# A change to a kernel

A Trainium2 kernel in raw Bass. Each change is traced through the code before it is run; then its result is given, and at the end why.

## The inputs

From the reference program:

~~~python
D_MODEL = 1024
BATCH = 1
SEQ = 512
DEPTH = 2
RMS_EPS = 1e-6
SSD_D_INNER = D_MODEL
SSD_HEAD_DIM = 64
SSD_HEADS = SSD_D_INNER // SSD_HEAD_DIM
SSD_GROUPS = 2
SSD_HEADS_PER_GROUP = SSD_HEADS // SSD_GROUPS
SSD_STATE = 128
SSD_CONV = 4
SSD_CONV_DIM = SSD_D_INNER + 2 * SSD_GROUPS * SSD_STATE
SSD_CHUNK = 128
SSD_NORM_EPS = 1e-5
RET_HEADS = 4
RET_QK_DIM = D_MODEL // 2
RET_V_DIM = D_MODEL
RET_QK_HEAD = RET_QK_DIM // RET_HEADS
RET_V_HEAD = RET_V_DIM // RET_HEADS
RET_CHUNK = 128
ROPE_BASE = 10000.0
IN_WIDTHS = (SSD_D_INNER, SSD_CONV_DIM, SSD_HEADS, RET_QK_DIM, RET_QK_DIM, RET_V_DIM, RET_V_DIM)
IN_PROJ_DIM = SSD_D_INNER + SSD_CONV_DIM + SSD_HEADS + 2 * RET_QK_DIM + 2 * RET_V_DIM
MIX_WIDTH = SSD_D_INNER + RET_V_DIM
RWKV_HEAD = 64
RWKV_HEADS = D_MODEL // RWKV_HEAD
RWKV_DECAY_LORA = 64
RWKV_A_LORA = 64
RWKV_GATE_LORA = 160
RWKV_LN_EPS = 64e-5
MOE_GROUPS = 4
MOE_EXPERTS_PER_GROUP = 4
MOE_EXPERTS = MOE_GROUPS * MOE_EXPERTS_PER_GROUP
~~~

The reference program's inputs, by name, type and shape:

~~~text
x: float32 [1, 512, 1024]
norm_mix_w: float32 [2, 1024]
norm_ffn_w: float32 [2, 1024]
norm_final_w: float32 [1024]
w_in_e: float32 [1, 1024, 5648]
ssd_conv_w: float32 [1, 4, 1536]
ssd_conv_b: float32 [1, 1536]
ssd_dt_bias: float32 [1, 16]
ssd_a_log: float32 [1, 16]
ssd_d: float32 [1, 16]
ssd_norm_w: float32 [1, 1024]
w_out_e: float32 [1, 2048, 1024]
rw_mu: float32 [1, 6, 1024]
rw_wr: float32 [1, 1024, 1024]
rw_wk: float32 [1, 1024, 1024]
rw_wv: float32 [1, 1024, 1024]
rw_wo: float32 [1, 1024, 1024]
rw_w0: float32 [1, 1024]
rw_w1: float32 [1, 1024, 64]
rw_w2: float32 [1, 64, 1024]
rw_a0: float32 [1, 1024]
rw_a1: float32 [1, 1024, 64]
rw_a2: float32 [1, 64, 1024]
rw_g1: float32 [1, 1024, 160]
rw_g2: float32 [1, 160, 1024]
rw_kk: float32 [1, 1024]
rw_ka: float32 [1, 1024]
rw_rk: float32 [1, 16, 64]
rw_lnx_w: float32 [1, 1024]
rw_lnx_b: float32 [1, 1024]
moe_wg: float32 [2, 1024, 4]
moe_bg: float32 [2, 4]
moe_we: float32 [2, 1024, 16]
moe_be: float32 [2, 16]
moe_w1: float32 [2, 16, 1024, 512]
moe_w3: float32 [2, 16, 1024, 512]
moe_w2: float32 [2, 16, 512, 1024]
~~~

## The kernel

This version passes the check below. Parts that the changes do not touch are left out, as marked.

~~~python
# ... lines 1 to 4 stand in the diff
ALU = mybir.AluOpType
ACT = mybir.ActivationFunctionType
F32 = mybir.dt.float32
I32 = mybir.dt.int32
U32 = mybir.dt.uint32
AX = mybir.AxisListType
P = 128
SEQ, D = 512, 1024
NT = SEQ // P
KD = D // P
HALF = 512
DEPTH = 2
RMS_EPS = 1e-6
S_HEADS, S_HD, S_GROUPS, S_N, S_CONV = 16, 64, 2, 128, 4
S_HPG = S_HEADS // S_GROUPS
XBC_BLOCKS = (D + 2 * S_GROUPS * S_N) // P
XPAD = SEQ + S_CONV - 1
R_HEADS, R_QK, R_V = 4, 128, 256
MOV = 4
# ... lines 24 to 26 left out
GROUPS, EPG = 4, 4
# ... lines 28 to 31 left out
UNIT_LISTS = 2 * EXPERTS + 1
# ... lines 33 to 41 left out
ROUTED = GROUPS + EXPERTS
PADDED = 3 * EPG - 2
# ... lines 44 to 53 left out
PAIRS = ((("x", 0), ("x", HALF)), (("q", 0), ("k", 0)), (("v", 0), ("v", HALF)), (("z", 0), ("z", HALF)), (("g", 0), ("g", HALF)))
# ... lines 55 to 66 left out
def shape_constants():
# ... lines 68 to 70 left out
    upto = (i[:, None] <= i[None, :])
    before = (i[:, None] < i[None, :])
    after = (i[:, None] > i[None, :])
# ... lines 74 to 84 left out
    common = np.concatenate([ident, upto, before, after, same_half, half_sel, visit, np.ones((P, P)), fold, slot_of, row_of, iota16, np.tile(head, (P, 1)), more, expert_step, row_half, -2 * visit - 1], 1).astype(f)
# ... lines 86 to 96 left out
C_IDENT, C_UPTO, C_BEFORE, C_AFTER, C_SAME = (P * n for n in range(5))
# ... lines 98 to 110 left out
L0_RET = 0
L0_QDEC = R_HEADS * P
# ... lines 113 to 118 left out
        self.engine, self.sem, self.n = engine, sem, 0
# ... lines 120 to 136 left out
    def semaphore(self, name):
        self.phase_semaphores.append(self.nc.alloc_semaphore(name))
        return self.phase_semaphores[-1]
# ... lines 140 to 143 left out
def wide(ap, *shape):
    return ap.to_broadcast(list(shape))
# ... lines 146 to 157 left out
class Norm:
    def __init__(self, t, tag, w_col, xn, ut, ms, banks, used=(None,) * NT, ffn=False):
        self.t, self.w_col, self.xn, self.ut, self.ms, self.banks, self.used = t, w_col, xn, ut, ms, banks, used
        self.s_ms, self.s_root, self.s_inv = (t.semaphore(f"{tag}_{n}") for n in ("ms", "root", "inverse"))
# ... lines 162 to 167 left out
    def root(self, act, m):
        act.wait_ge(self.s_ms, m + 1)
        self.t.nc.scalar.activation(self.ms[:, m:m + 1], self.ms[:, m:m + 1], ACT.Sqrt, bias=self.t.eps[:, 0:1]).then_inc(self.s_root, 1)
    def squares(self, act, m, ready, count):
        act.wait_ge(ready, count)
        self.t.nc.scalar.activation(self.xn[:, m, :], self.t.h[:, m, :], ACT.Square, accum_out=self.ms[:, m:m + 1]).then_inc(self.s_ms, 1)
# ... lines 174 to 176 left out
    def inverse(self, dve, m):
        dve.wait_ge(self.s_root, m + 1)
        self.t.nc.vector.reciprocal(self.ms[:, m:m + 1], self.ms[:, m:m + 1]).then_inc(self.s_inv, 1)
    def scale(self, act, m):
        act.wait_ge(self.s_inv, m + 1)
        self.t.nc.scalar.activation(self.xn[:, m, :], self.t.h[:, m, :], ACT.Copy, scale=self.ms[:, m:m + 1]).then_inc(self.s_xn, 1)
# ... lines 183 to 230 left out
class Combine:
    PAIRS = ((0, 1), (3, 4), (5, 6), (7, 2))
    def __init__(self, t, layer, rows):
        self.t, self.rows = t, rows
        sem = lambda n: t.semaphore(f"combine{layer}_{n}")
        self.s_row = [sem(f"row{i}") for i in range(2 * NT)]
        self.s_mask, self.s_masked, self.s_spread, self.s_turned, self.s_kept, self.s_part, self.s_add = (
            sem(n) for n in ("mask", "masked", "spread", "turned", "kept", "last_part", "added"))
# ... lines 239 to 273 left out
        ch.add(nc.vector.scalar_tensor_tensor(out=self.rel[0], in0=self.gone, scalar=float(FAR), in1=self.pos[:, :, :], op0=ALU.mult, op1=ALU.add))
# ... lines 275 to 326 left out
    def done(self, m):
        return 2 * NT + 2 * m + 2
class CombinedNorm:
    def __init__(self, t, c, tag, w_col, xn, ut, layer, rows, w_next):
        self.t, self.w_next = t, w_next.rearrange("(k p) n -> p k n", p=P)
        ms = c.enter_context(t.nc.sbuf_tensor(f"{tag}_ms", [P, NT], F32))
        self.norm = Norm(t, tag, w_col, xn, ut, ms, Combine.PAIRS)
# ... lines 334 to 339 left out
    def vector(self, dve):
        for m in range(NT):
            self.rows.add(dve, m)
            if m:
                self.norm.inverse(dve, m - 1)
        self.norm.inverse(dve, NT - 1)
        for m in range(NT):
            self.norm.evacuate(dve, m)
    def scalar(self, act):
        for m in range(NT):
            self.norm.squares(act, m, self.rows.s_add, self.rows.done(m))
            self.norm.root_of_sum(act, m)
            if m:
                self.norm.scale(act, m - 1)
        self.norm.scale(act, NT - 1)
    def tensor(self, pe):
        for m in range(NT):
            self.norm.transposes(pe, m)
class FirstNorm:
    LOADS = ("w0", "narrow", "w1", "rows", "w2", "layer0", "w3")
    HELD = {"w0": 1, "narrow": NT - 1}
    def __init__(self, t, c, a, xn, ut):
        self.t, self.a = t, a
        ms = c.enter_context(t.nc.sbuf_tensor("mix0_ms", [P, NT], F32))
        self.norm = Norm(t, "mix0", t.col("mix0"), xn, ut, ms, [(2 * m, 2 * m + 1) for m in range(NT)])
        self.root_table = c.enter_context(t.nc.sbuf_tensor("mix0_root_table", [P, 1], F32))
        self.s_eps = t.semaphore("eps_set")
    def sync(self, sp):
# ... lines 368 to 371 left out
        for what in self.LOADS:
# ... lines 373 to 380 left out
            else:
                slot = int(what[1])
                kh, c0 = ((0, 2 * HALF), (1, 2 * HALF), (0, 0), (0, HALF))[slot]
                sp.dma_start(t.ring[slot // 2][:, slot % 2 * HK:(slot % 2 + 1) * HK, :], win[:, kh * HK:(kh + 1) * HK, X0 + c0:X0 + c0 + HALF]
                             ).then_inc(t.s_win[slot], 16)
    def scalar(self, act):
        t, a, norm = self.t, self.a, self.norm
        act.dma_start(t.common[:, :], a["common"]).then_inc(t.s_const, 16)
        act.dma_start(t.cols[:, :], a["cols"]).then_inc(t.s_const, 16)
        act.wait_ge(self.s_eps, 3)
        t.nc.scalar.activation(self.root_table[:, :], t.eps[:, 0:1], ACT.Sqrt)
        for m in range(NT):
            norm.root(act, m)
            norm.scale(act, m)
    def vector(self, dve):
        t, norm = self.t, self.norm
        for i, eps in enumerate((RMS_EPS, 1e-5, LN_EPS)):
            t.nc.vector.memset(t.eps[:, i:i + 1], eps).then_inc(self.s_eps, 1)
        for m in range(NT):
            dve.wait_ge(t.s_x[m], 16)
            norm.mean_square(dve, m)
            norm.inverse(dve, m)
            if m == 2:
                dve.wait_ge(t.s_const, 2 * 16)
                norm.evacuate(dve, 0)
        for m in range(1, NT):
            norm.evacuate(dve, m)
        dve.wait_ge(norm.s_ev, 2 * NT)
    def tensor(self, pe):
        pe.wait_ge(self.t.s_const, 2 * 16)
        for m in range(NT):
            self.norm.transposes(pe, m)
        pe.wait_ge(self.norm.s_ev, 2 * NT)
def in_proj_phase(t, a, xn, xs, ut, s2, s3, s4, parts, xbc, xc, z, g, v, q, k, dt, bt, qr, kr, qt, kt, kd, tmp, a_dt, cum, ecum, ea):
# ... lines 415 to 453 left out
    def result(p, c, half):
        i, j = int(c[0]) - 1, int(c[1]) - 1
        kind, c0 = PAIRS[p][j]
# ... lines 457 to 465 left out
    with ExitStack() as c:
# ... lines 467 to 482 left out
        begin = FirstNorm(t, c, a, xn, ut)
        block = c.enter_context(nc.Block())
        @block.sync
        def _(sp):
            begin.sync(sp)
            def load(p, part):
                i, j = int(part[0]) - 1, int(part[1]) - 1
                kind, c0 = PAIRS[p][j]
# ... lines 491 to 686 left out
        def _(pool):
            for p in range(len(PAIRS)):
                part = {n: slots[slot] for n, slot in place[p].items()}
                def landed(n):
                    pool.wait_ge(t.s_win[place[p][n]], loaded[(p, n)])
                landed("11")
                landed("12")
                nc.gpsimd.tensor_tensor(part["12"], part["12"], part["11"], ALU.subtract).then_inc(s_t, 1)
                landed("22")
                pool.wait_ge(s_t, 4 * p + 1)
                pool.wait_ge(s_pe, made[("prod", p, "P3", 1)])
                nc.gpsimd.tensor_tensor(part["22"], part["22"], part["12"], ALU.subtract).then_inc(s_t, 1)
                pool.wait_ge(s_t, 4 * p + 2)
                pool.wait_ge(s_pe, made[("prod", p, "P1", 1)])
                nc.gpsimd.tensor_tensor(part["11"], part["22"], part["11"], ALU.subtract).then_inc(s_t, 1)
                landed("21")
                pool.wait_ge(s_pe, made[("prod", p, "P2", 1)])
                nc.gpsimd.tensor_tensor(part["21"], part["21"], part["22"], ALU.subtract).then_inc(s_t, 1)
            nc.gpsimd.memset(t.zero[:, :], 0.0)
        @block.vector
        def _(dve):
# ... lines 708 to 720 left out
            def conv(b):
                ch.link(nc.vector.tensor_scalar(xc[:, b, :], xbc[:, b, 0:SEQ], cw[:, b:b + 1], cb[:, b:b + 1],
                                                ALU.mult, ALU.add))
                for j in range(1, S_CONV):
                    w = cw[:, j * XBC_BLOCKS + b:j * XBC_BLOCKS + b + 1]
                    ins = nc.vector.scalar_tensor_tensor(out=xc[:, b, :], in0=xbc[:, b, j:j + SEQ], scalar=w,
# ... lines 727 to 729 left out
                    else:
                        ins.then_inc(s_conv, 1)
# ... lines 732 to 777 left out
            for h in range(R_HEADS):
                hs = slice(h * R_QK, (h + 1) * R_QK)
# ... lines 780 to 783 left out
def rope(nc, chain, t, dst, src, tmp, s_done):
# ... lines 785 to 789 left out
    for m in range(NT):
        c = wide(cos[:, m, :].unsqueeze(1), P, R_HEADS, h)
        s = wide(sin[:, m, :].unsqueeze(1), P, R_HEADS, h)
        x1, x2, y1, y2 = s4[:, m, :, 0:h], s4[:, m, :, h:], d4[:, m, :, 0:h], d4[:, m, :, h:]
        chain.add(nc.vector.tensor_tensor(y1, x1, c, ALU.mult))
        chain.add(nc.vector.tensor_tensor(tmp[:, 0, m], x2, s, ALU.mult))
        chain.add(nc.vector.tensor_tensor(y2, x1, s, ALU.mult))
        chain.add(nc.vector.tensor_tensor(tmp[:, 1, m], x2, c, ALU.mult))
    chain.wait()
    for m in range(NT):
# ... lines 800 to 930 stand in the diff
    LAST = [(prod, half) for prod in ("P1", "P5", "P3", "P2", "P6") for half in range(2)] + [("P7", 0), ("P4", 0), ("P7", 1), ("P4", 1)]
    SOURCES = 2
    TURNED = (6, 7)
    GOES_TO = {"P1": "11", "P5": "22", "P3": "12", "P2": "11", "P6": "12", "P7": "22", "P4": "21"}
    def __init__(self, t, c, a, y, yr, mt, early_sums, late_sums, first):
        self.t, self.y, self.yr, self.mt, self.first = t, y, yr, mt, first
        self.w = a["w_out_e"][0].rearrange("(j k p) n -> j p k n", p=P, k=KD)
        sem = lambda n: t.semaphore(f"wout_{n}")
        self.s_yr, self.s_yr_ev, self.s_scaled, self.s_tr, self.s_ev = sem("yr_turned"), sem("yr_kept"), sem("ssd_scaled"), sem("turned"), sem("kept")
        self.s_pe, self.s_add, self.s_t, self.s_left = sem("product"), sem("added"), sem("weight_sums"), sem("token_sums")
        self.norm = ffn_norm(t, c, 0, [(2 * (m % 2), 2 * (m % 2) + 1) for m in range(NT)], (None, None, 0, 1))
# ... lines 942 to 990 left out
    def product(self, pe, p, prod, half, waits):
        t, nc = self.t, self.t.nc
        a_bank, c_bank, b_bank = self.banks(p, half)
        bank = {"P5": c_bank, "P3": c_bank, "P2": b_bank}.get(prod, a_bank)
# ... lines 995 to 998 left out
        if (p, prod) == (0, "P5"):
            waits["scores"](pe)
# ... lines 1001 to 1018 left out
        t, norm = self.t, self.norm
# ... lines 1020 to 1047 left out
    def scalar(self, act):
        t, norm = self.t, self.norm
        for n in range(KD):
            act.wait_ge(self.s_tr, n + 1)
            t.nc.scalar.activation(self.mt[:, n, :], t.bank[self.TURNED[n % 2]][:, :], ACT.Copy, scale=t.col("ssdn")[:, n:n + 1]).then_inc(self.s_ev, 1)
        for m in range(NT - 1):
            norm.root(act, m)
            norm.scale(act, m)
        norm.squares(act, NT - 1, self.s_add, len(self.added))
        norm.root_of_sum(act, NT - 1)
        norm.copy_parts(act, 0, NT - 1)
        norm.copy_parts(act, NT - 1, NT)
    def token_sums(self, engine, p):
# ... lines 1061 to 1064 left out
        engine.wait_ge(self.s_left, 4 * p + 1)
        owner.tensor_tensor(late_low, late_low, late_high, ALU.add).then_inc(self.s_left, 1)
        engine.wait_ge(self.s_left, 4 * p + 2)
        owner.tensor_tensor(left["P6"], late_low, early_low, ALU.subtract).then_inc(self.s_left, 1)
        engine.wait_ge(self.s_left, 4 * p + 3)
# ... lines 1070 to 1093 left out
        bank = {"P5": c_bank, "P3": c_bank, "P2": b_bank}.get(prod, a_bank)
        i, j = (int(n) - 1 for n in self.GOES_TO[prod])
        dve.wait_ge(self.s_pe, self.made[(p, prod, half)])
        before = {"P2": (p, "P1", half), "P6": (p, "P3", half), "P7": (p, "P5", half)}.get(prod)
# ... lines 1098 to 1107 left out
    def vector(self, dve):
        t, norm = self.t, self.norm
        def squares(m, last):
            dve.wait_ge(self.s_add, self.added[last])
            norm.mean_square(dve, m)
# ... lines 1113 to 1117 left out
        for prod, half in self.LAST:
            self.add(dve, 1, prod, half)
            if prod == "P6":
                squares(half, (1, "P6", half))
                norm.inverse(dve, half)
            if (prod, half) == ("P4", 0):
                squares(2, (1, "P4", 0))
                norm.inverse(dve, 2)
                norm.evacuate(dve, 0)
        for m in range(1, NT):
# ... lines 1128 to 1134 stand in the diff
    nh = NT * S_HEADS
    with ExitStack() as c:
        s_seg = t.semaphore("ssd_segments")
        s_e = t.semaphore("ssd_decays")
        s_cb = t.semaphore("ssd_scores")
        s_cbm = t.semaphore("ssd_scores_masked")
        s_mov = t.semaphore("ssd_steps_spread")
# ... lines 1142 to 1145 left out
        s_y = t.semaphore("ssd_y")
        s_h = t.semaphore("ssd_state")
        s_t = t.semaphore("ssd_y_read")
        s_dve = t.semaphore("ssd_dve")
        s_pool = t.semaphore("ssd_pool")
        s_skip = t.semaphore("ssd_skip")
# ... lines 1152 to 1161 stand in the diff
            def front(u):
                m, gr = steps[u]
                if u >= MOV:
                    pe.wait_ge(s_mov, S_HPG * (u - MOV + 1))
                for i in range(2):
                    if u:
                        pe.wait_ge(s_e, 2 * (u - 1) + i + 1)
                    nc.tensor.matmul(t.bank[i][:, :], t.common[:, C_AFTER:C_AFTER + P], mov[:, u % MOV, i * HALF:(i + 1) * HALF],
                                     start=True, stop=True).then_inc(s_seg, 1)
                if u:
                    pe.wait_ge(s_cbm, u)
# ... lines 1173 to 1179 stand in the diff
                    front(u + 1)
                out.turn_retention(pe, u)
                pe.wait_ge(s_m, u + 1)
# ... lines 1183 to 1185 left out
                for h in range(S_HPG):
                    mm = nc.tensor.matmul(t.bank[5 + u % 2][:, h * S_HD:(h + 1) * S_HD], e[:, u % 2, h, :],
                                          xdt[:, u % 2, h * S_HD:(h + 1) * S_HD], start=True, stop=True)
                if m + 1 < NT:
                    if u:
                        pe.wait_ge(s_h, u)
                    mm = nc.tensor.matmul(t.bank[7][:, :], bt[:, m, gr * P:(gr + 1) * P], xde[:, u % 2, :], start=True, stop=True)
                if m:
                    pe.wait_ge(s_h, u - 1)
                    pe.wait_ge(s_t, u)
                    mm = nc.tensor.matmul(t.bank[3][:, :], xc[:, KD + S_GROUPS + gr, ms], state[:, gr, :], start=True, stop=True)
                mm.then_inc(s_y, 1)
            out.tensor(pe, {"y": lambda pe: pe.wait_ge(s_t, len(steps) - 1), "scores": lambda pe: pe.wait_ge(s_t, len(steps)),
# ... lines 1199 to 1204 stand in the diff
                nc.scalar.activation(y1[:, u % 2, :], y[:, m, gr * w:(gr + 1) * w], ACT.Square, accum_out=ss[:, u:u + 1]).then_inc(s_ms, 1)
            for u, (m, gr) in enumerate(steps):
                if u >= 2:
                    act.wait_ge(s_y, u - 1)
# ... lines 1209 to 1211 left out
                if u + MOV < len(steps):
                    for h in range(S_HPG):
                        col = (u + MOV) * S_HPG + h
                        nc.scalar.activation(mov[:, u % MOV, h * P:(h + 1) * P], t.common[:, C_UPTO:C_UPTO + P], ACT.Copy,
                                             scale=a_dt[:, col:col + 1]).then_inc(s_mov, 1)
# ... lines 1217 to 1219 left out
            for u in range(len(steps) - 2, len(steps)):
                squares(act, u)
            act.wait_ge(s_ms, len(steps))
            nc.scalar.activation(ss[:, :], ss[:, :], ACT.Sqrt, bias=t.eps[:, 1:2], scale=1.0 / w).then_inc(s_rs, 1)
            act.wait_ge(s_rs, 2)
            for u, (m, gr) in enumerate(steps):
                if u % 2:
                    gs = slice(gr * w, (gr + 1) * w)
                    nc.scalar.activation(y[:, m, gs], y[:, m, gs], ACT.Copy, scale=ss[:, u:u + 1]).then_inc(out.s_scaled, 1)
# ... lines 1229 to 1234 stand in the diff
                x = xs[:, m, gr * w:(gr + 1) * w].rearrange("p (h d) -> p h d", h=S_HPG)
                xd = xdt[:, u % 2, :].rearrange("p (h d) -> p h d", h=S_HPG)
                xe = xde[:, u % 2, :].rearrange("p (h d) -> p h d", h=S_HPG)
                if u >= 2:
                    pool.wait_ge(s_y, u - 1)
                dts = dt[:, m, gr * S_HPG:(gr + 1) * S_HPG]
                ch.link(nc.gpsimd.tensor_tensor(xd, x, wide(dts.unsqueeze(2), P, S_HPG, S_HD), ALU.mult))
                nc.gpsimd.tensor_tensor(xe, xd, wide(ecum[:, 2 * nh + c0:2 * nh + c0 + S_HPG].unsqueeze(2), P, S_HPG, S_HD),
                                        ALU.mult).then_inc(s_x, 1)
                if 0 < m < NT - 1:
                    pool.wait_ge(s_h, u - 1)
                    nc.gpsimd.tensor_tensor(decayed[:, gr, :].rearrange("p (h d) -> p h d", h=S_HPG),
                                            state[:, gr, :].rearrange("p (h d) -> p h d", h=S_HPG),
                                            wide(ecum[:, nh + c0:nh + c0 + S_HPG].unsqueeze(2), P, S_HPG, S_HD), ALU.mult).then_inc(s_dec, 1)
                nc.gpsimd.tensor_tensor(x, x, wide(t.row("dskip")[:, gr * S_HPG:(gr + 1) * S_HPG].unsqueeze(2), P, S_HPG, S_HD),
                                        ALU.mult).then_inc(s_skip, 1)
# ... lines 1251 to 1256 stand in the diff
                c0 = m * S_HEADS + gr * S_HPG
                gs = slice(gr * w, (gr + 1) * w)
                yy = y1[:, u % 2, :]
                dve.wait_ge(s_skip, u + 1)
                dve.wait_ge(s_y, u + 1)
                if u >= 2:
                    dve.wait_ge(s_ms, u - 1)
                if m + 1 < NT:
                    if m:
                        dve.wait_ge(s_dec, u - 1)
                        nc.vector.tensor_tensor(state[:, gr, :], decayed[:, gr, :], t.bank[7][:, :], ALU.add).then_inc(s_h, 1)
                    else:
                        nc.vector.tensor_copy(state[:, gr, :], t.bank[7][:, :]).then_inc(s_h, 1)
# ... lines 1270 to 1275 left out
                else:
                    nc.vector.tensor_tensor(yy, xs[:, m, gs], t.bank[5 + u % 2][:, :], ALU.add).then_inc(s_t, 1)
                dve.wait_ge(s_t, u + 1)
                nc.vector.tensor_tensor(y[:, m, gs], yy, z[:, m, gs], ALU.mult).then_inc(s_gate, 1)
            for u in range(len(steps)):
# ... lines 1281 to 1283 left out
                nc.vector.tensor_tensor(cbm[:, u % 2, :], t.bank[2][:, 0:P], t.common[:, C_UPTO:C_UPTO + P], ALU.mult).then_inc(s_cbm, 1)
                dve.wait_ge(s_cbm, u + 1)
                dve.wait_ge(s_e, 2 * (u + 1))
                nc.vector.tensor_tensor(e[:, u % 2], e[:, u % 2], wide(cbm[:, u % 2, :].unsqueeze(1), P, S_HPG, P), ALU.mult).then_inc(s_m, 1)
# ... lines 1288 to 1292 left out
            dve.wait_ge(s_rs, 1)
            nc.vector.reciprocal(ss[:, :], ss[:, :]).then_inc(s_rs, 1)
            dve.wait_ge(s_rs, 2)
            for u, (m, gr) in enumerate(steps):
                if u % 2 == 0:
                    gs = slice(gr * w, (gr + 1) * w)
                    nc.vector.tensor_scalar(y[:, m, gs], y[:, m, gs], ss[:, u:u + 1], None, ALU.mult).then_inc(out.s_scaled, 1)
# ... lines 1300 to 1308 left out
def ffn_norm(t, c, layer, banks, used):
    A = views(t, AT_FFN, [("ut", (KD, SEQ)), ("xn", (NT, D)), ("padded", (NT * ROUTED // EPG * PADDED,)), ("parts", (SEQ,))])
# ... lines 1311 to 1313 left out
def moe(t, a, layer, first, ending):
# ... lines 1315 to 1321 left out
    A = views(t, AT_FFN, [("ut", (KD, SEQ)), ("xn", (NT, D))])
# ... lines 1323 to 1327 left out
    ut, bank = A["ut"], t.bank
# ... lines 1329 to 1331 left out
    with ExitStack() as c:
        sem = lambda n: t.semaphore(f"moe{layer}_{n}")
        s_exp, s_route, s_pick, s_prefix, s_rank = (sem(n) for n in ("exp", "route", "picked", "prefixes", "ranked"))
        s_meta, s_inv, s_free, s_gates = sem("meta"), sem("inverse"), sem("x_free"), sem("gates_done")
# ... lines 1336 to 1344 left out
        s_half, s_y, s_ye, s_st = sem("w2_used"), sem("y"), sem("y_evacuated"), sem("y_stored")
# ... lines 1346 to 1362 left out
        begin, incl = (sb(n, [P, UNIT_LISTS]) for n in ("begin", "incl"))
# ... lines 1364 to 1383 left out
        after = ending(t, c)
        ending_rows = after.rows
        ending_rows.bind(A["ut"], pos, n_all, views(t, AT_ROWS, [("turned", (4, SEQ))])["turned"], b["y"], b["y2"])
        block = c.enter_context(nc.Block())
        halves = t.xrows.rearrange("r (h n) -> (r h) n", h=2)
        large_rows, small_rows = t.xg[0:REGION, :], t.xg[REGION:REGION + MAX_VISITS * SMALL, :]
        before, ones = t.common[:, C_BEFORE:C_BEFORE + P], t.common[:, C_ONES:C_ONES + P]
# ... lines 1391 to 1594 left out
        def _(dve):
# ... lines 1596 to 1608 left out
            bias = t.row(f"mb{layer}").rearrange("p (g e) -> p g e", e=EPG)
# ... lines 1610 to 1847 left out
def rwkv_proj_phase(t, a, ut, xj, sg, lora, weights, sigma, ag, r, k, v, g, kkn, sq, root, tmp, keep, u):
    nc = t.nc
    R, DOWN, UP, G1, K0_, V0_, G2 = (0, 1, 2, 3, 4, 6, 7, 8), 5, 9, 25, 27, 35, 43
# ... lines 1851 to 1859 left out
    up = weights[:, KD * P:KD * P + D]
    gate_down = weights[:, KD * P + D:].rearrange("p (k n) -> p k n", k=KD)
    gate_up = t.ring[0].rearrange("p k n -> p (k n)")[:, 0:2 * D]
    with ExitStack() as c:
        sem = lambda n: t.semaphore(f"rw_{n}")
# ... lines 1865 to 1872 left out
        block = c.enter_context(nc.Block())
# ... lines 1874 to 1876 left out
        def _(sp):
            def half_of(name, half, slot):
                sp.dma_start(t.ring[slot][:, :, :], a[name][0].rearrange("(k p) n -> p k n", p=P)[:, :, half * HALF:(half + 1) * HALF]
                             ).then_inc(s_w[slot], 16)
            sp.dma_start(weights[:, 0:2 * D], a["rw_lora"][0]).then_inc(s_lora, 16)
            sp.dma_start(weights[:, 2 * D:4 * D], a["rw_lora"][1]).then_inc(s_gate, 16)
            for name, half, slot, done in (("rw_wk", 0, 0, R[3] + 1), ("rw_wk", 1, 1, R[7] + 1), ("rw_wv", 0, 0, K0_ + 4), ("rw_wv", 1, 1, K0_ + 8)):
                sp.wait_ge(s_pe, done)
                half_of(name, half, slot)
            sp.wait_ge(s_pe, V0_ + 4)
            sp.dma_start(gate_up, a["rw_g2"]).then_inc(s_w[0], 16)
# ... lines 1888 to 2073 left out
                nc.vector.tensor_scalar(keep["up"], flat(keep["mid"]), LOG_DECAY, None, ALU.mult).then_inc(s_d, 1)
# ... lines 2075 to 2121 left out
        def _(pool):
            ch = Chain(pool, s_pool)
            for b in range(KD):
                pt, pinv = tmp["pt"][:, b % 2, :, 1:], tmp["pinv"][:, b % 2].rearrange("p m n -> p (m n)")
                by_chunk = r[:, b, :].rearrange("p (m n) -> p m n", m=NT)
                pool.wait_ge(s_p, EXPS * (b + 1))
                pool.wait_ge(s_rk, b + 1)
                nc.gpsimd.tensor_tensor(by_chunk, by_chunk, pt, ALU.mult).then_inc(s_out, 1)
                ch.link(nc.gpsimd.tensor_tensor(ag[:, b, :], ag[:, b, :], kkn[:, b, :], ALU.mult))
                nc.gpsimd.tensor_tensor(ag[:, b, :], ag[:, b, :], pinv, ALU.mult).then_inc(s_out, 1)
# ... lines 2132 to 2176 left out
        self.s_step, self.s_c, self.s_sq, self.s_var, self.s_rt, self.s_bv, self.s_y = (
            t.semaphore(f"{tag}_{n}") for n in ("norm", "centred", "squares", "var", "root", "bonus_v", "y_done"))
# ... lines 2179 to 2200 left out
    def scale(self, m):
        nc = self.t.nc
        self.dve.wait_ge(self.s_rt, self.begun(m) + 1)
        self.ch.link(nc.vector.reciprocal(self.var[:, m, :], self.var[:, m, :]))
        self.ch.link(nc.vector.tensor_tensor(self.heads(self.y[:, m, :]), self.heads(self.y[:, m, :]), self.per_head(self.var[:, m, :]), ALU.mult))
# ... lines 2206 to 2214 left out
    def squares(self, pool, m):
        nc, n = self.t.nc, self.begun(m)
        pool.wait_ge(self.s_c, n + 1)
        if n:
            pool.wait_ge(self.s_var, n)
        nc.gpsimd.tensor_tensor(self.sq, self.y[:, m, :], self.y[:, m, :], ALU.mult).then_inc(self.s_sq, 1)
        bonus = self.keep["bonus"][:, m * W_HEADS:(m + 1) * W_HEADS]
        nc.gpsimd.tensor_tensor(self.heads(self.v[:, m, :]), self.heads(self.v[:, m, :]), self.per_head(bonus), ALU.mult).then_inc(self.s_bv, 1)
def rwkv_scan_phase(t, a, sigma, ag, r, k, v, g, btok, ktok, u, state, keep, wo_ring, s_w):
# ... lines 2224 to 2239 left out
    with ExitStack() as c:
        sem = lambda n: t.semaphore(f"scan_{n}")
# ... lines 2242 to 2247 left out
        s_sc, s_sc_e, s_rhs, s_rhs_e, s_sa, s_sa_e = (sem(n) for n in ("scores", "scores_masked", "rhs", "rhs_evacuated", "sa", "sa_evacuated"))
        s_up, s_up_e, s_y, s_y_e, s_st = (sem(n) for n in ("update", "update_added", "y", "y_evacuated", "state"))
        block = c.enter_context(nc.Block())
# ... lines 2251 to 2263 left out
        def _(sp):
            wo = a["rw_wo"][0].rearrange("(k p) n -> p k n", p=P)
            sp.wait_ge(s_x6, 4)
            sp.wait_ge(s_set, 24)
            for i, name in enumerate(("lnw", "lnb")):
                sp.dma_start(u[name], wide(a["lnx"][i:i + 1, :], P, D)).then_inc(s_ln, 16)
            sp.wait_ge(s_up, 2 * (NT - 1))
            sp.dma_start(wo_ring[0], wo[:, :, 0:HALF]).then_inc(s_w[0], 16)
            sp.wait_ge(s_sc, 3 * len(steps) - 1)
            sp.dma_start(wo_ring[1], wo[:, :, HALF:D]).then_inc(s_w[1], 16)
        @block.tensor
        def _(pe):
# ... lines 2276 to 2283 left out
            def scores(it, kind):
                m, p = steps[it]
                ms = slice(m * P, (m + 1) * P)
                _, left, right, _ = KINDS[kind]
                f = 6 * it + 2 * kind
                if f >= 2:
                    pe.wait_ge(s_sc_e, f - 1)
                for j in range(4):
                    for rr in range(2):
                        mm = nc.tensor.matmul(t.bank[5 + (f + rr) % 3][:, j * P:(j + 1) * P], left[half(rr), 4 * p + j, ms],
                                              right[half(rr), 4 * p + j, ms], start=True, stop=True)
                mm.then_inc(s_sc, 1)
# ... lines 2296 to 2569 left out
def rwkv_out_phase(t, a, y, v, g, lnw, lnb, sq, mt, ring, s_w, keep, first):
    nc = t.nc
    LAST = NT - 1
    with ExitStack() as c:
        sem = lambda n: t.semaphore(f"out_{n}")
        s_tr, s_ev, s_pe, s_add = sem("transposed"), sem("evacuated"), sem("product"), sem("added")
        normed = HeadNorm(t, c, "out", y, v, g, lnw, lnb, sq, keep)
        norm = ffn_norm(t, c, 1, [(2 * (m % 2), 1 + 2 * (m % 2)) for m in range(NT)], (None, None, 0, 1))
        block = c.enter_context(nc.Block())
        @block.sync
        def _(sp):
            sp.wait_ge(normed.s_y, 1)
            first.load(sp)
            norm.store(sp, 1)
        @block.gpsimd
        def _(pool):
            normed.squares(pool, LAST)
# ... lines 2587 to 2648 left out
        def _(dve):
            def residual(m):
                for half in range(2):
                    dve.wait_ge(s_pe, 2 * m + half + 1)
                    hs = t.h[:, m, half * HALF:(half + 1) * HALF]
# ... lines 2654 to 2669 left out
def rwkv(t, a):
# ... lines 2671 to 2681 left out
    T = views(t, RING, [("pinv", (2, NT, P)), ("pt", (2, NT, P + 1)), ("x", (3, SEQ))])
# ... lines 2683 to 2694 left out
    state = t.zero.rearrange("p (b n) -> p b n", b=KD)
# ... lines 2696 to 2702 left out
class CombinedFinal:
    def __init__(self, t, c, a, out, w, rows, y):
        sem = lambda n: t.semaphore(f"final_{n}")
        self.t, self.out, self.w, self.y, self.final_w = t, out, w, y, a["final_w"]
        self.s_w, self.s_ms, self.s_root, self.s_inv, self.s_y, self.s_out = (sem(n) for n in ("weight", "ms", "root", "inverse", "y", "out"))
        self.ms = c.enter_context(t.nc.sbuf_tensor("final_ms", [P, NT], F32))
        self.rows = Combine(t, DEPTH - 1, rows)
    def tensor(self, pe):
        pass
# ... lines 2712 to 2717 left out
    def scalar(self, act):
        nc, ms = self.t.nc, self.ms
        for m in range(NT):
            act.wait_ge(self.rows.s_add, self.rows.done(m))
            nc.scalar.activation(self.y[:, m, :], self.t.h[:, m, :], ACT.Square, accum_out=ms[:, m:m + 1]).then_inc(self.s_ms, 1)
            act.wait_ge(self.s_ms, m + 1)
            nc.scalar.activation(ms[:, m:m + 1], ms[:, m:m + 1], ACT.Sqrt, bias=self.t.eps[:, 0:1], scale=1.0 / D).then_inc(self.s_root, 1)
    def vector(self, dve):
        nc, ms = self.t.nc, self.ms
        def finish(m):
            dve.wait_ge(self.s_root, m + 1)
            nc.vector.reciprocal(ms[:, m:m + 1], ms[:, m:m + 1]).then_inc(self.s_inv, 1)
            dve.wait_ge(self.s_inv, m + 1)
            nc.vector.scalar_tensor_tensor(out=self.y[:, m, :], in0=self.t.h[:, m, :], scalar=ms[:, m:m + 1], in1=self.w[:, :], op0=ALU.mult,
                                           op1=ALU.mult).then_inc(self.s_y, 1)
        for m in range(NT):
            self.rows.add(dve, m)
            if m == 0:
                dve.wait_ge(self.s_w, 16)
            else:
                finish(m - 1)
        finish(NT - 1)
# ... lines 2740 to 2757 left out
AT_FFN = 32832
RING = 2 * KD * HALF
def trunk(nc, a, out):
    with ExitStack() as c:
        t = Trunk(nc)
        sb = lambda name, shape, dt=F32: c.enter_context(nc.sbuf_tensor(name, shape, dt))
        t.h = sb("h", [P, NT, D])
        t.cols, t.rows = sb("cols", [P, N_COLS]), sb("rows", [P, N_ROWS])
        t.common, t.l0c = sb("common", [P, C_ALL]), sb("layer0", [P, L0_ALL])
# ... lines 2767 to 2770 left out
        t.eps = sb("eps", [P, 3])
# ... lines 2772 to 2775 left out
        t.bank = [c.enter_context(nc.psum_tensor(f"bank{i}", [P, HALF], F32)) for i in range(8)]
# ... lines 2777 to 2779 left out
        t.s_win = [c.enter_context(nc.semaphore(f"w_in_loaded{i}")) for i in range(4)]
        t.s_wout = [c.enter_context(nc.semaphore(f"w_out_loaded{i}")) for i in range(4)]
        t.s_rows = [c.enter_context(nc.semaphore(f"rows_stored{i}")) for i in range(DEPTH)]
        t.s_x = [c.enter_context(nc.semaphore(f"x_loaded{m}")) for m in range(NT)]
        t.s_const, t.s_more = c.enter_context(nc.semaphore("constants_loaded")), c.enter_context(nc.semaphore("more_constants_loaded"))
        t.s_layer0 = c.enter_context(nc.semaphore("layer0_loaded"))
        t.s_wr = [c.enter_context(nc.semaphore(f"w_r_loaded{i}")) for i in range(2)]
        t.s_clear = c.enter_context(nc.semaphore("slots_cleared"))
# ... lines 2788 to 2791 left out
        A = views(t, at, [("ut", (KD, SEQ)), ("xbc", (XBC_BLOCKS, XPAD)), ("xc", (XBC_BLOCKS, SEQ)), ("z", (NT, D)), ("g", (NT, D)),
# ... lines 2793 to 2802 left out
        R = views(t, at_xbc, [("qr", (NT, HALF)), ("kr", (NT, HALF)), ("kd", (NT, HALF))])
        qt, kt = (A[n].rearrange("p m n -> p (m n)").rearrange("p (h n) -> p h n", h=R_HEADS) for n in "qk")
        xs = views(t, at_xbc, [("xs", (NT, D))])["xs"]
# ... lines 2806 to 2809 left out
        in_proj_phase(t, a, xn, xs, A["ut"], low["s2"], low["s3"], s4, parts, A["xbc"], A["xc"], A["z"], A["g"], A["v"], A["q"], A["k"], A["dt"], A["bt"],
                      R["qr"], R["kr"], qt, kt, R["kd"], tmp, A["a_dt"], A["cum"], A["ecum"], A["ea"])
        T = views(t, at_tmp, [("s", (2, R_HEADS, P))])
        T2 = views(t, RING - 2 * R_HEADS * R_V, [("state", (2, R_HEADS, R_V))])
# ... lines 2814 to 2820 stand in the diff
        mt = views(t, at_z, [("mt", (2 * KD, SEQ))])["mt"]
        token = (HK, SEQ // 2)
        O1 = views(t, at_ut, [("s2", token), ("s3", token), ("s4", token)])
        O2 = views(t, AT_FFN + 2 * KD * SEQ + NT * ROUTED // EPG * PADDED + SEQ, [("s2", token), ("s3", token)])
        O3 = views(t, AT_W2_FREE, [("s4", token)])
# ... lines 2826 to 2832 stand in the diff
        rows0 = views(t, RING, [("rows", (2 * NT, D))])["rows"]
        moe(t, a, 0, first, lambda t, c: CombinedNorm(t, c, "mix1", t.col("mix1"), xn1, ut1, 0, rows0, a["rw_wr"][0]))
        first = rwkv(t, a)
        F = views(t, 0, [("y", (NT, D)), ("free", (NT, D)), ("rows", (2 * NT, D))])
        moe(t, a, 1, first, lambda t, c: CombinedFinal(t, c, a, out, t.zero, F["rows"], F["y"]))
def kernel(**inputs):
    import concourse.bacc as bacc
    from concourse.bass_utils import run_bass_kernel_spmd
# ... lines 2841 to 2846 left out
    common, layer0 = shape_constants()
# ... lines 2848 to 2878 left out
~~~

## The check

Each version is built for the chip and then run in the instruction-level simulator with its race detector on. The run must end, and the outputs must be finite and agree with the reference within bounds. A version can fail by a data race, a semaphore race, a deadlock, NaN or inf, wrong values, a read of memory that it has not written, or a refusal by the build. The simulator fills memory that was never written with NaN and refuses most reads of bytes that still belong to an earlier tile. The race detector takes semaphore waits and drains, with what follows from them, as order. Queue order serves between TensorE's matmuls and transposes, except in the row-tile case below; on another engine it does not order a compute instruction's write after an earlier compute instruction's read, whatever the distance. It also counts as data races, when nothing orders them, two engines on one PSUM bank and 32-partition quadrant, reads included; two matmuls from different row tiles of one tiling mode into one bank and quadrant; and two Pool instructions in which different Q7 cores both read or both write the same 16 partitions, the cores being counted from each operand's start partition. A wait on an engine's compute instruction covers its earlier compute instructions. Most reads of SBUF or PSUM bytes last written under another tensor's name are refused, padding included.

## Change 1, to the kernel above

~~~diff
--- before.py
+++ after.py
@@ -1,4 +1,5 @@
 from contextlib import ExitStack
+from dataclasses import dataclass
 import concourse.bass as bass
 import numpy as np
 from concourse import mybir
@@ -800,131 +801,148 @@
         y1, y2 = d4[:, m, :, 0:h], d4[:, m, :, h:]
         nc.vector.tensor_tensor(y1, y1, tmp[:, 0, m], ALU.subtract).then_inc(s_done, 1)
         nc.vector.tensor_tensor(y2, y2, tmp[:, 1, m], ALU.add).then_inc(s_done, 1)
-def retention_phase(t, qt, kt, kd, v, g, s, state, yraw, y, a_dt, mov):
+@dataclass
+class SimpleEngines:
+    tensor: object
+    scalar: object
+    vector: object
+    gpsimd: object
+    after_products: object
+    banks_read: object
+    steps_spread: object
+    done: object
+def retention(t, c, qt, kt, kd, v, g, s, state, yraw, y, a_dt, mov):
     nc = t.nc
     gamma = [1.0 - 2.0 ** (-5.0 - h) for h in range(R_HEADS)]
-    with ExitStack() as c:
-        s_qk = t.semaphore("ret_scores")
-        s_msk = t.semaphore("ret_masked")
-        s_y = t.semaphore("ret_y")
-        s_up = t.semaphore("ret_update")
-        s_st = t.semaphore("ret_state")
-        s_raw = t.semaphore("ret_raw")
-        s_ms = t.semaphore("ret_ms")
-        s_rt = t.semaphore("ret_root")
-        s_rs = t.semaphore("ret_rs")
-        s_g = t.semaphore("ret_gated")
-        ss = c.enter_context(nc.sbuf_tensor("ret_ss", [P, NT, R_HEADS], F32))
-        block = c.enter_context(nc.Block())
-        @block.tensor
-        def _(pe):
-            def scores(m):
-                ms = slice(m * P, (m + 1) * P)
-                if m >= 2:
-                    pe.wait_ge(s_msk, m - 1)
-                for h in range(R_HEADS):
-                    mm = nc.tensor.matmul(t.bank[m % 2][:, h * P:(h + 1) * P], kt[:, h, ms], qt[:, h, ms], start=True, stop=True)
-                mm.then_inc(s_qk, 1)
-            scores(0)
-            for m in range(NT):
-                if m + 1 < NT:
-                    scores(m + 1)
-                    if m:
-                        pe.wait_ge(s_st, R_HEADS * m)
-                    for h in range(R_HEADS):
-                        mm = nc.tensor.matmul(t.bank[6 + h // 2][:, (h % 2) * R_V:(h % 2 + 1) * R_V], kd[:, m, h * P:(h + 1) * P],
-                                              v[:, m, h * R_V:(h + 1) * R_V], start=True, stop=True)
-                    mm.then_inc(s_up, 1)
-                pe.wait_ge(s_msk, m + 1)
-                if m >= 2:
-                    pe.wait_ge(s_raw, R_HEADS * (m - 1))
+    s_qk = t.semaphore("ret_scores")
+    s_msk = t.semaphore("ret_masked")
+    s_y = t.semaphore("ret_y")
+    s_up = t.semaphore("ret_update")
+    s_st = t.semaphore("ret_state")
+    s_raw = t.semaphore("ret_raw")
+    s_ms = t.semaphore("ret_ms")
+    s_rt = t.semaphore("ret_root")
+    s_rs = t.semaphore("ret_rs")
+    s_g = t.semaphore("ret_gated")
+    s_done = t.semaphore("ret_done")
+    s_spread = t.semaphore("ret_steps_spread")
+    ss = c.enter_context(nc.sbuf_tensor("ret_ss", [P, NT, R_HEADS], F32))
+    def tensor(pe):
+        def scores(m):
+            ms = slice(m * P, (m + 1) * P)
+            if m >= 2:
+                pe.wait_ge(s_msk, m - 1)
+            for h in range(R_HEADS):
+                mm = nc.tensor.matmul(t.bank[m % 2][:, h * P:(h + 1) * P], kt[:, h, ms], qt[:, h, ms], start=True, stop=True)
+            mm.then_inc(s_qk, 1)
+        scores(0)
+        for m in range(NT):
+            if m + 1 < NT:
+                scores(m + 1)
                 if m:
                     pe.wait_ge(s_st, R_HEADS * m)
                 for h in range(R_HEADS):
-                    o = t.bank[2 + 2 * (m % 2) + h // 2][:, (h % 2) * R_V:(h % 2 + 1) * R_V]
-                    mm = nc.tensor.matmul(o, s[:, m % 2, h, :], v[:, m, h * R_V:(h + 1) * R_V], start=True, stop=m == 0)
+                    mm = nc.tensor.matmul(t.bank[6 + h // 2][:, (h % 2) * R_V:(h % 2 + 1) * R_V], kd[:, m, h * P:(h + 1) * P],
+                                          v[:, m, h * R_V:(h + 1) * R_V], start=True, stop=True)
+                mm.then_inc(s_up, 1)
+            pe.wait_ge(s_msk, m + 1)
+            if m >= 2:
+                pe.wait_ge(s_raw, R_HEADS * (m - 1))
+            if m:
+                pe.wait_ge(s_st, R_HEADS * m)
+            for h in range(R_HEADS):
+                o = t.bank[2 + 2 * (m % 2) + h // 2][:, (h % 2) * R_V:(h % 2 + 1) * R_V]
+                mm = nc.tensor.matmul(o, s[:, m % 2, h, :], v[:, m, h * R_V:(h + 1) * R_V], start=True, stop=m == 0)
+                if m:
+                    mm = nc.tensor.matmul(o, qt[:, h, m * P:(m + 1) * P], state[:, (m - 1) % 2, h, :], start=False, stop=True)
+            mm.then_inc(s_y, 1)
+    def scalar(act):
+        def root(act, m):
+            act.wait_ge(s_ms, R_HEADS * (m + 1))
+            nc.scalar.activation(ss[:, m, :], ss[:, m, :], ACT.Sqrt, bias=t.eps[:, 0:1]).then_inc(s_rt, 1)
+        def scale(act, m):
+            act.wait_ge(s_rs, m + 1)
+            act.wait_ge(s_g, m + 1)
+            for h in range(R_HEADS):
+                hs = slice(h * R_V, (h + 1) * R_V)
+                nc.scalar.activation(y[:, m, hs], y[:, m, hs], ACT.Copy, scale=ss[:, m, h:h + 1]).then_inc(s_done, 1)
+        for m in range(NT):
+            act.wait_ge(s_y, m + 1)
+            for h in range(R_HEADS):
+                o = t.bank[2 + 2 * (m % 2) + h // 2][:, (h % 2) * R_V:(h % 2 + 1) * R_V]
+                nc.scalar.activation(yraw[:, m, h * R_V:(h + 1) * R_V], o, ACT.Copy,
+                                     scale=t.l0c[:, L0_QDEC + h:L0_QDEC + h + 1]).then_inc(s_raw, 1)
+            if m:
+                root(act, m - 1)
+            if m >= 2:
+                scale(act, m - 2)
+        root(act, NT - 1)
+        scale(act, NT - 2)
+    def gpsimd(pool):
+        upto = wide(t.common[:, C_UPTO:C_UPTO + P].unsqueeze(1), P, S_HPG, P)
+        for u in range(MOV):
+            c0 = u * S_HPG
+            nc.gpsimd.tensor_tensor(mov[:, u, :].rearrange("p (h n) -> p h n", h=S_HPG), upto,
+                                    wide(a_dt[:, c0:c0 + S_HPG].unsqueeze(2), P, S_HPG, P), ALU.mult).then_inc(s_spread, 1)
+        for m in range(NT - 1):
+            pool.wait_ge(s_ms, R_HEADS * (m + 1))
+            nc.gpsimd.tensor_tensor(y[:, m, :], yraw[:, m, :], g[:, m, :], ALU.mult).then_inc(s_g, 1)
+    def vector(dve):
+        table = t.l0c[:, L0_RET:L0_RET + R_HEADS * P].rearrange("p (h n) -> p h n", h=R_HEADS)
+        def squares(m):
+            dve.wait_ge(s_raw, R_HEADS * (m + 1))
+            for h in range(R_HEADS):
+                hs = slice(h * R_V, (h + 1) * R_V)
+                nc.vector.tensor_tensor_reduce(y[:, m, hs], yraw[:, m, hs], yraw[:, m, hs], 1.0 / R_V, 0.0, ALU.mult, ALU.add,
+                                               ss[:, m, h:h + 1]).then_inc(s_ms, 1)
+        def inverse(m):
+            dve.wait_ge(s_rt, m + 1)
+            nc.vector.reciprocal(ss[:, m, :], ss[:, m, :]).then_inc(s_rs, 1)
+        def norm(m):
+            dve.wait_ge(s_rs, m + 1)
+            for h in range(R_HEADS):
+                hs = slice(h * R_V, (h + 1) * R_V)
+                nc.vector.scalar_tensor_tensor(out=y[:, m, hs], in0=yraw[:, m, hs], scalar=ss[:, m, h:h + 1],
+                                               in1=g[:, m, hs], op0=ALU.mult, op1=ALU.mult).then_inc(s_done, 1)
+        for m in range(NT):
+            dve.wait_ge(s_qk, m + 1)
+            if m >= 2:
+                dve.wait_ge(s_y, m - 1)
+            nc.vector.tensor_tensor(s[:, m % 2], t.bank[m % 2][:, :].rearrange("p (h n) -> p h n", h=R_HEADS), table,
+                                    ALU.mult).then_inc(s_msk, 1)
+            if m + 1 < NT:
+                dve.wait_ge(s_up, m + 1)
+                if m:
+                    dve.wait_ge(s_st, R_HEADS * m)
+                if m >= 2:
+                    dve.wait_ge(s_y, m)
+                for h in range(R_HEADS):
+                    up = t.bank[6 + h // 2][:, (h % 2) * R_V:(h % 2 + 1) * R_V]
                     if m:
-                        mm = nc.tensor.matmul(o, qt[:, h, m * P:(m + 1) * P], state[:, (m - 1) % 2, h, :], start=False, stop=True)
-                mm.then_inc(s_y, 1)
-        @block.scalar
-        def _(act):
-            def root(act, m):
-                act.wait_ge(s_ms, R_HEADS * (m + 1))
-                nc.scalar.activation(ss[:, m, :], ss[:, m, :], ACT.Sqrt, bias=t.eps[:, 0:1]).then_inc(s_rt, 1)
-            def scale(act, m):
-                act.wait_ge(s_rs, m + 1)
-                act.wait_ge(s_g, m + 1)
-                for h in range(R_HEADS):
-                    hs = slice(h * R_V, (h + 1) * R_V)
-                    nc.scalar.activation(y[:, m, hs], y[:, m, hs], ACT.Copy, scale=ss[:, m, h:h + 1])
-            for m in range(NT):
-                act.wait_ge(s_y, m + 1)
-                for h in range(R_HEADS):
-                    o = t.bank[2 + 2 * (m % 2) + h // 2][:, (h % 2) * R_V:(h % 2 + 1) * R_V]
-                    nc.scalar.activation(yraw[:, m, h * R_V:(h + 1) * R_V], o, ACT.Copy,
-                                         scale=t.l0c[:, L0_QDEC + h:L0_QDEC + h + 1]).then_inc(s_raw, 1)
-                if m:
-                    root(act, m - 1)
-                if m >= 2:
-                    scale(act, m - 2)
-            root(act, NT - 1)
-            scale(act, NT - 2)
-        @block.gpsimd
-        def _(pool):
-            upto = wide(t.common[:, C_UPTO:C_UPTO + P].unsqueeze(1), P, S_HPG, P)
-            for u in range(MOV):
-                c0 = u * S_HPG
-                nc.gpsimd.tensor_tensor(mov[:, u, :].rearrange("p (h n) -> p h n", h=S_HPG), upto,
-                                        wide(a_dt[:, c0:c0 + S_HPG].unsqueeze(2), P, S_HPG, P), ALU.mult)
-            for m in range(NT - 1):
-                pool.wait_ge(s_ms, R_HEADS * (m + 1))
-                nc.gpsimd.tensor_tensor(y[:, m, :], yraw[:, m, :], g[:, m, :], ALU.mult).then_inc(s_g, 1)
-        @block.vector
-        def _(dve):
-            table = t.l0c[:, L0_RET:L0_RET + R_HEADS * P].rearrange("p (h n) -> p h n", h=R_HEADS)
-            def squares(m):
-                dve.wait_ge(s_raw, R_HEADS * (m + 1))
-                for h in range(R_HEADS):
-                    hs = slice(h * R_V, (h + 1) * R_V)
-                    nc.vector.tensor_tensor_reduce(y[:, m, hs], yraw[:, m, hs], yraw[:, m, hs], 1.0 / R_V, 0.0, ALU.mult, ALU.add,
-                                                   ss[:, m, h:h + 1]).then_inc(s_ms, 1)
-            def inverse(m):
-                dve.wait_ge(s_rt, m + 1)
-                nc.vector.reciprocal(ss[:, m, :], ss[:, m, :]).then_inc(s_rs, 1)
-            def norm(m):
-                dve.wait_ge(s_rs, m + 1)
-                for h in range(R_HEADS):
-                    hs = slice(h * R_V, (h + 1) * R_V)
-                    nc.vector.scalar_tensor_tensor(out=y[:, m, hs], in0=yraw[:, m, hs], scalar=ss[:, m, h:h + 1],
-                                                   in1=g[:, m, hs], op0=ALU.mult, op1=ALU.mult)
-            for m in range(NT):
-                dve.wait_ge(s_qk, m + 1)
-                if m >= 2:
-                    dve.wait_ge(s_y, m - 1)
-                nc.vector.tensor_tensor(s[:, m % 2], t.bank[m % 2][:, :].rearrange("p (h n) -> p h n", h=R_HEADS), table,
-                                        ALU.mult).then_inc(s_msk, 1)
-                if m + 1 < NT:
-                    dve.wait_ge(s_up, m + 1)
-                    if m:
-                        dve.wait_ge(s_st, R_HEADS * m)
-                    if m >= 2:
-                        dve.wait_ge(s_y, m)
-                    for h in range(R_HEADS):
-                        up = t.bank[6 + h // 2][:, (h % 2) * R_V:(h % 2 + 1) * R_V]
-                        if m:
-                            ins = nc.vector.scalar_tensor_tensor(out=state[:, m % 2, h, :], in0=state[:, (m - 1) % 2, h, :],
-                                                                 scalar=gamma[h] ** P, in1=up, op0=ALU.mult, op1=ALU.add)
-                        else:
-                            ins = nc.vector.tensor_copy(state[:, m % 2, h, :], up)
-                        ins.then_inc(s_st, 1)
-                if m:
-                    squares(m - 1)
-                if m >= 2:
-                    inverse(m - 2)
-            inverse(NT - 2)
-            squares(NT - 1)
-            inverse(NT - 1)
-            norm(NT - 1)
+                        ins = nc.vector.scalar_tensor_tensor(out=state[:, m % 2, h, :], in0=state[:, (m - 1) % 2, h, :],
+                                                             scalar=gamma[h] ** P, in1=up, op0=ALU.mult, op1=ALU.add)
+                    else:
+                        ins = nc.vector.tensor_copy(state[:, m % 2, h, :], up)
+                    ins.then_inc(s_st, 1)
+            if m:
+                squares(m - 1)
+            if m >= 2:
+                inverse(m - 2)
+        inverse(NT - 2)
+        squares(NT - 1)
+        inverse(NT - 1)
+        norm(NT - 1)
+    def after_products(engine):
+        engine.wait_ge(s_y, NT)
+    def banks_read(engine):
+        engine.wait_ge(s_msk, NT)
+        engine.wait_ge(s_raw, R_HEADS * NT)
+        engine.wait_ge(s_st, R_HEADS * (NT - 1))
+    def steps_spread(engine):
+        engine.wait_ge(s_spread, MOV)
+    def done(engine):
+        engine.wait_ge(s_done, R_HEADS * NT)
+    return SimpleEngines(tensor, scalar, vector, gpsimd, after_products, banks_read, steps_spread, done)
 class OutProjection:
     ORDER = [("P1", 0), ("P1", 1), ("P2", 0)] + [(prod, half) for prod in ("P5", "P3") for half in range(2)] + [("P2", 1)] + [
         (prod, half) for prod in ("P6", "P7", "P4") for half in range(2)]
@@ -1128,7 +1146,7 @@
             norm.evacuate(dve, m)
         norm.inverse(dve, NT - 1)
         norm.scale_on_vector(dve, NT - 1)
-def ssd_phase(t, xc, xs, bt, z, dt, a_dt, mov, ecum, e, xdt, xde, state, decayed, y1, cbm, y, ending):
+def ssd_phase(t, beginning, xc, xs, bt, z, dt, a_dt, mov, ecum, e, xdt, xde, state, decayed, y1, cbm, y, ending):
     nc = t.nc
     steps = [(m, gr) for m in range(NT) for gr in range(S_GROUPS)]
     w = S_HPG * S_HD
@@ -1152,10 +1170,12 @@
         s_ms = t.semaphore("ssd_ms")
         s_rs = t.semaphore("ssd_rs")
         ss = c.enter_context(nc.sbuf_tensor("ssd_ss", [P, len(steps)], F32))
+        begin = beginning(t, c)
         out = ending(t, c)
         block = c.enter_context(nc.Block())
         @block.sync
         def _(sp):
+            begin.done(sp)
             out.sync(sp)
         @block.tensor
         def _(pe):
@@ -1173,7 +1193,11 @@
                 ms = slice(m * P, (m + 1) * P)
                 nc.tensor.matmul(t.bank[2][:, 0:P], xc[:, KD + gr, ms], xc[:, KD + S_GROUPS + gr, ms],
                                  start=True, stop=True).then_inc(s_cb, 1)
+            begin.tensor(pe)
+            begin.banks_read(pe)
+            begin.steps_spread(pe)
             front(0)
+            begin.done(pe)
             for u, (m, gr) in enumerate(steps):
                 ms = slice(m * P, (m + 1) * P)
                 if u + 1 < len(steps):
@@ -1199,6 +1223,7 @@
                             "state": lambda pe: pe.wait_ge(s_h, len(steps) - S_GROUPS)})
         @block.scalar
         def _(act):
+            begin.scalar(act)
             def squares(act, u):
                 m, gr = steps[u]
                 act.wait_ge(s_gate, u + 1)
@@ -1229,6 +1254,8 @@
             out.scalar(act)
         @block.gpsimd
         def _(pool):
+            begin.gpsimd(pool)
+            begin.after_products(pool)
             ch = Chain(pool, s_pool)
             for u, (m, gr) in enumerate(steps):
                 c0 = m * S_HEADS + gr * S_HPG
@@ -1251,6 +1278,7 @@
             out.gpsimd(pool, lambda pool: pool.wait_ge(s_gate, len(steps)))
         @block.vector
         def _(dve):
+            begin.vector(dve)
             ch = Chain(dve, s_dve)
             def tail(u):
                 m, gr = steps[u]
@@ -2814,7 +2842,7 @@
         yr = views(t, at_xc, [("yr", (NT, D))])["yr"]
         yraw = views(t, 0, [("yraw", (NT, D))])["yraw"]
         S3 = {**views(t, at_ut, [("mov", (MOV, S_HPG * P))]), **views(t, at_xbc + NT * D, [("y1", (2, HALF)), ("cbm", (2, P))])}
-        retention_phase(t, qt, kt, R["kd"], A["v"], A["g"], T["s"], T2["state"], yraw, yr, A["a_dt"], S3["mov"])
+        beginning = lambda t, c: retention(t, c, qt, kt, R["kd"], A["v"], A["g"], T["s"], T2["state"], yraw, yr, A["a_dt"], S3["mov"])
         S1 = views(t, at_q, [("e", (2, S_HPG, P)), ("xdt", (2, HALF)), ("xde", (2, HALF))])
         S2 = views(t, at_tmp, [("state", (S_GROUPS, HALF)), ("decayed", (S_GROUPS, HALF))])
         ys = A["v"]
@@ -2826,7 +2854,7 @@
         t.recycle_semaphores()
         first = FirstExpert(t, a, 0)
         out_projection = lambda t, c: OutProjection(t, c, a, ys, yr, mt, (O1["s2"], O1["s3"], O1["s4"]), (O2["s2"], O2["s3"], O3["s4"]), first)
-        ssd_phase(t, A["xc"], xs, A["bt"], A["z"], A["dt"], A["a_dt"], S3["mov"], A["ecum"], S1["e"], S1["xdt"], S1["xde"],
+        ssd_phase(t, beginning, A["xc"], xs, A["bt"], A["z"], A["dt"], A["a_dt"], S3["mov"], A["ecum"], S1["e"], S1["xdt"], S1["xde"],
                   S2["state"], S2["decayed"], S3["y1"], S3["cbm"], ys, out_projection)
         xn1 = views(t, RING + 7 * KD * SEQ, [("xn", (NT, D))])["xn"]
         ut1 = views(t, RING, [("ut", (KD, SEQ))])["ut"]
~~~

### Trace

**Step 1. Hunks in order.**
- Import of `dataclass`: host only.
- `retention_phase` becomes `retention(t, c, ...)`. It returns closures instead of opening its own block. New semaphores: `ret_done` and `ret_steps_spread`. `s_done` goes on the ACT scales and the DVE `norm`, `s_spread` on the Pool `mov` products. Banks 0-7, `s`, `state`, `yraw`, `yr`, `mov` and `ret_ss` are as before.
- `ssd_phase` gains `beginning`, called before `ending`, so `ret_ss` now lives beside `ssd_ss`.
- SP: `begin.done(sp)` before `out.sync`.
- PE: `begin.tensor`, `banks_read`, `steps_spread`, `front(0)`, `done`, then the loop.
- ACT, Pool, DVE: the retention part first; Pool also takes `after_products`.
- `trunk`: a lambda replaces the call, and retention's semaphores are now allocated after `t.recycle_semaphores()`.

**Step 2. What the removed block ordered.** Its end separated every retention access from every SSD access. Each overlapping pair now needs a semaphore path. From the views, in floats:
- `e` (2048), `xdt` (1024) and `xde` (1024) at `at_q` lie where q and k, hence `qt` and `kt`, are expected.
- `y1` and `cbm` at `at_xbc + 4096` lie on `kd`, since `qr` and `kr` take 2 × 2048 first.
- SSD `state` at `at_tmp` lies on retention `s` (1024 floats each). `decayed` starts 1024 later, past `s`.
- `ys` is `A["v"]`.
- `mt` (8192) at `at_z` covers z and the following 4096, which the layout suggests is `g`.
- `yraw` at 0 and `T2["state"]` at 6144..8191 lie inside RING = 8192.

**Step 3. Semaphore totals.** With NT=4 and R_HEADS=4, ACT runs `scale(0)` at m=2, `scale(1)` at m=3 and `scale(2)` after the loop: 12 increments. DVE `norm(3)` adds 4. `done` waits for 16, the whole total, so no subset coming from two engines can satisfy it early. `s_spread` reaches MOV=4, all from Pool. `s_y` reaches 4, `s_msk` 4, `s_raw` 16, and `s_st` 12 (m=0,1,2), which equals `R_HEADS * (NT - 1)`. Every new wait asks for a reachable full count.

**Step 4. Can the engines wait in a ring?** PE after `begin.tensor` needs `s_msk` 4, `s_raw` 16, `s_st` 12 and `s_spread` 4.
- Pool issues the four `mov` products before any wait.
- DVE at m=3 waits `s_qk` 4 and `s_y` 2, then runs `squares(2)` and `inverse(1)`, the last needing `s_rt` 2.
- ACT at m=2 runs `root(1)` on `s_ms` 8 from `squares(1)`, which DVE does in its m=2 trip. `scale(0)` needs `s_rs` 1 and `s_g` 1: `inverse(0)` at m=2, and Pool on `s_ms` 4.
- At m=3 ACT does `root(2)` on `s_ms` 12 and `scale(1)` on `s_rs` 2, `s_g` 2. DVE `inverse(2)` then meets `s_rt` 3, followed by `squares(3)`; ACT `root(3)` meets `s_ms` 16; DVE `inverse(3)` gives `s_rs` 4 and `norm(3)` runs.

None of these needs SSD work from PE, so `begin.done(pe)` after `front(0)` is also met. Pool's `after_products` needs only `s_y` 4. No ring forms.

**Step 5. PSUM.** `front(0)` writes banks 0 and 1, last read by DVE as scores (`s_msk` 4), and bank 2, read by ACT as raw output (`s_raw` 16). Banks 3, 4 and 5 are also behind `s_raw`; 6 and 7 were read by DVE for the state update, behind `s_st` 12. All three waits precede `front(0)`. Could ACT reading bank 0 in SSD meet DVE still reading it in retention? SSD data in bank 0 is announced through `s_seg`, after PE took `s_msk` 4; the precise ACT wait is in lines 1209 to 1211, left out. The PSUM page asks for ordering by bank × quadrant, and the visible chain supplies it at the PE.

**Step 6. Pool over `kt`.** At u=0 there is no `s_y` wait of SSD, so `xdt` and `xde` are written straight away. Might PE still be reading `kt`? `engine.wait_ge(s_y, NT)` comes first; its fourth increment is on the last matmul of m=3, and matmuls complete in program order, so all reads of `qt`, `kt`, `kd` and `v` are finished. The scaling of `x` touches `xs`, which no retention closure reads. `decayed` is clear of `s`. Pool's own previous operands (`yraw`, `g`, `a_dt`, `upto`, `mov`, `yr`) do not meet these writes, and both streams use all 128 partitions, so each Q7 core keeps its own sixteen.

**Step 7. DVE and ACT after their retention part.** DVE writes `cbm` over `kd` from bank 2 data of `front(0)`, queued after every product; the wait is in lines 1281 to 1283, left out, but PE's order puts the data after the reads. `state` over `s` and `y` over `v` follow `dve.wait_ge(s_y, u + 1)` of SSD, itself after the retention products. ACT writes `e` over `qt` using banks 0 and 1, again downstream of PE. ACT's later `mov` rewrites follow PE's `steps_spread`, hence Pool's writes too, provided the omitted ACT lines consume `s_seg`, as the segment product in PSUM demands.

**Step 8. `mov` reaching PE.** Formerly Pool's `mov` products had no increment and the block end ordered them. Now `.then_inc(s_spread, 1)` and `begin.steps_spread(pe)` stand before the first matmul reading `mov[:, 0, :]`. `front(1)` to `front(3)` are covered by the same full count; `front(4)` uses `s_mov`.

**Step 9. `yr` and `mt`.** `out.turn_retention(pe, u)` reads `yr`, written finally by ACT (rows 0-2) and DVE (row 3). `begin.done(pe)` precedes the loop. Its 16 also imply that Pool's reads of `g` are over (`s_g` fed each scale), and `norm(3)` read `g` before incrementing. Evacuation into `mt` follows a transpose, so it cannot overwrite `g` early. SSD itself reads `xc` from block KD=8 on, past the eight blocks holding `yr`.

**Step 10. Ring loads.** `out.sync` may load weights over `yraw` and `T2["state"]`. At `s_done` 16, Pool's products, DVE's squares and `norm` and ACT's scales are complete; PE's last read of `state` came before `s_y` 4, which precedes `s_raw` 16 and so `s_ms` 16 and `norm`. A later semaphore bound from the DMA page, one per slot, is not altered here.

**Step 11. Build.** `ret_ss` costs 64 bytes during SSD; growth is small. Names `T`, `T2`, `S3` exist when the lambda runs. Twelve retention semaphores join the SSD phase against the 256 on the core, of which some are reserved; the allocator's remaining stock is not printed, but a dozen is modest. Operands and engines are unchanged instructions.

**Step 12. Weighing.** No fault was found. The riskiest new access is Pool's early write of `xdt` and `xde` over `kt`, closed by `engine.wait_ge(s_y, NT)`; next is the ring load over `yraw`, closed by `begin.done(sp)`. What remains uncertain lies in omitted lines: the bank used by `turn_retention` and the ACT waits. The forecast is a pass.

Verdict before the run: it passes the check (chance of passing: 88 in 100).

### Result

The version passed the check.

## Why change 1 passed

A near version deadlocked:

~~~text
DeadlockException: Deadlock detected!
simulate(): machine quiescent with 30 timeline(s) still parked — deadlock:
  core 0 I-1431: parked on SemWait { wait: SyncWait { sync_type: semaphore, id: 153, ant_name: Some("ret_done"), wait_mode: sem_ge_imm, wait_value: Some(16), wait_reg: None }, receive_overhead_ns: 0 }
  core 0 I-1538: parked on SemWait { wait: SyncWait { sync_type: semaphore, id: 153, ant_name: Some("ret_done"), wait_mode: sem_ge_imm, wait_value: Some(16), wait_reg: None }, receive_overhead_ns: 12 }
[cut]
~~~

From that version to this one:

~~~diff
--- before.py
+++ after.py
@@ -866,5 +866,5 @@
             for h in range(R_HEADS):
                 hs = slice(h * R_V, (h + 1) * R_V)
-                nc.scalar.activation(y[:, m, hs], y[:, m, hs], ACT.Copy, scale=ss[:, m, h:h + 1])
+                nc.scalar.activation(y[:, m, hs], y[:, m, hs], ACT.Copy, scale=ss[:, m, h:h + 1]).then_inc(s_done, 1)
         for m in range(NT):
             act.wait_ge(s_y, m + 1)
~~~

The place most likely to break was the new count behind `ret_done`. Once retention's own block is gone, `begin.done(sp)` and `begin.done(pe)` both run `engine.wait_ge(s_done, R_HEADS * NT)`, a wait for 16.

DVE's `norm(NT - 1)` gives 4. The other 12 come from ACT's `scale`, called for m = 0, 1 and 2 with four heads each. That works only because its activation ends in `.then_inc(s_done, 1)`.

The near version lacks exactly that suffix and nothing else differs, so its semaphore stops at 4. The message shows two instructions, I-1431 and I-1538, parked on `ret_done` with `wait_value: Some(16)`. They are likely the SP and PE waits; the message names no engine. The other parked timelines are cut, and likely wait on work behind these two.

The deciding rule comes from the code: a `wait_ge` must not ask for more than the reachable increments add up to. In this version all 16 have to arrive, so passing the wait also means that every final write of `yr` has finished before `turn_retention` and the loads in `out.sync`.

The trace in hindsight. Step 3 decided it: it counted 12 increments from the three `scale` calls and 4 from `norm(3)`, equal to the wait for 16. That is the number that the near version misses. Step 4 then showed that none of these increments waits on SSD work from PE.



Steps 5 and 7 rested partly on left-out ACT and DVE lines, and step 12 left open the bank of `turn_retention`. Step 2 took the place of q, k and `g` from the layout. Step 11 could not see how many semaphores remained. The pass settles these doubts for the simulator and the build; a run on a chip is not run.

To carry over. When a block boundary is replaced by a counted semaphore, add up the increments of every engine that finishes part of the buffer, through all loop trips, and compare the sum with the wait's constant. Here one ACT line carries 12 of 16.
